# A change to a kernel

A Trainium2 kernel in raw Bass. Each change is traced through the code before it is run; then its result is given, and at the end why.

## The inputs

From the reference program:

~~~python
D_MODEL = 2048
BATCH = 1
SEQ = 256
DEPTH = 1
N_MIXERS = 2
N_HEADS = 16
HEAD_DIM = 128
N_KV_GROUPS = 4
HEADS_PER_GROUP = N_HEADS // N_KV_GROUPS
CMP_BLOCK = 32
CMP_STRIDE = 16
CMP_HIDDEN = 2 * HEAD_DIM
SEL_BLOCK = 64
SEL_TOPK = 16
WINDOW = 512
Q_BLOCK = 128
N_GATES = 3
KV_WIDTH = N_KV_GROUPS * HEAD_DIM
NSA_IN_COLS = N_HEADS * HEAD_DIM + 6 * KV_WIDTH + N_GATES * N_HEADS
REL_BUCKETS = 32
REL_MAX_DIST = 128
SSM_GROUP = 16
SSM_GROUPS = D_MODEL // SSM_GROUP
SSM_STATE = 64
D_FF = ((8 * D_MODEL + 2) // 3 + 255) // 256 * 256
N_NSA_LAYERS = (DEPTH + N_MIXERS - 1) // N_MIXERS
N_S5_LAYERS = DEPTH // N_MIXERS
RMS_EPS = 1e-6
NEG_INF = -1e30
FORCE_SCORE = 1e9
CHUNK = 64
MLSTM_HEADS = 8
MLSTM_WIDTH = D_MODEL
MLSTM_HEAD_DIM = MLSTM_WIDTH // MLSTM_HEADS
QK_CONV_WIDTH = 4
POOL_GROUPS = 4
POOL_WIDTH = D_MODEL // 2
POOL_GROUP_DIM = POOL_WIDTH // POOL_GROUPS
POOL_WINDOWS = (2, 4, 8, 16)
_drawn_inputs = setup_inputs
def setup_inputs(seed=0):
    out = dict(first_inputs(seed))
    for name, value in second_inputs(seed + 1).items():
        if name != "x":
            out[name + "_2"] = value
    return out
def setup_inputs(seed=0):
    import zlib
    import numpy as np
    out = dict(_drawn_inputs(seed))
    spreads = {}
    factors = {'mix_norm_g': 3.259,
     'cmp_pos_k': 7.917,
     'mlstm_i_bias_2': 64.0,
     'qk_conv_b_2': 8.0,
     'mlstm_norm_w_2': 3.088,
     'ffn_norm_g': 4.253,
     'cmp_pos_v': 2.715}
    for name, (base, spread) in spreads.items():
        noise = np.random.default_rng([zlib.crc32(name.encode()), seed]).standard_normal(out[name].shape)
        drawn = base * np.exp(spread * noise) if base else spread * noise
        out[name] = jnp.asarray(drawn.astype(out[name].dtype))
    for name, factor in factors.items():
        out[name] = (out[name] * factor).astype(out[name].dtype)
    return out
~~~

## The kernel

This version passes the check below. Parts that the changes do not touch are left out, as marked.

~~~python
import math
from contextlib import ExitStack, contextmanager
import numpy as np
import concourse.bass as bass
from concourse import mybir
F32 = mybir.dt.float32
F32R = mybir.dt.float32r
ACT = mybir.ActivationFunctionType
ALU = mybir.AluOpType
P = 128
S = 256
D = 2048
TT = S // P
KT = D // P
HEADS, GROUPS, DH = 16, 4, 128
HPG = HEADS // GROUPS
CB, CS = 32, 16
NC = (S - CB) // CS + 1
BUCKETS, MAX_DIST = 32, 128
FF = 5632
FKT = FF // P
# ... lines 22 to 27 left out
BLK, FT = 512, 4
HB, HT = BLK // 2, FT // 2
CC = 1024
NB = KT // 2
ND = FKT // 2
RING = 4
AHEAD = 3
NUP = FF // BLK
NML = 6 * NB
NMG = 3 * NB + NB // 2
# ... lines 38 to 40 left out
C_Q = C_VC + 4 * NB
C_OUT = C_Q + 4 * NB
C_UP = C_OUT + 4 * NB
C_DOWN = C_UP + 2 * NUP * NB
C_ML = C_DOWN + 4 * ND
C_MG = C_ML + 1 + 4 * NML
C_WO = C_MG + 4 * NMG
# ... lines 48 to 50 left out
B_OUT = B_Q + 2 * GROUPS
B_UP = B_OUT + 4
B_DOWN = B_UP + 2 * NUP
# ... lines 54 to 59 left out
PART, PARTS, HALF_ROWS = 16, 3, 64
STACK = HALF_ROWS + PARTS * PART
TRI = P + S
KC = 16
K1 = KC + S
O_SEL, O_CMP, O_WIN = 0, TRI, TRI + 32
PCOLS = O_WIN + TRI
Q_CONV, K_CONV, P_SC, P_W = 0, 20, 40, 42
P_HEAD = P_W + TT * PG
CUR = P_HEAD + max(POOLS)
# ... lines 70 to 75 stand in the diff
    return isinstance(gi, int) and gi == GROUPS - 1 and n == HPG - 1
class Pos:
    def __init__(self, base, i=0, n=0):
        if isinstance(i, int):
            base, i, n = base + i * n, 0, 0
        assert n % RING == 0
        self.base, self.i, self.n = base, i, n
    def at(self, j):
        return self.base + j if self.n == 0 else self.i * self.n + (self.base + j)
    def slot(self, j):
        return (self.base + j) % RING
    def lap(self, j):
        lap = (self.base + j) // RING
        return lap if self.n == 0 else self.i * (self.n // RING) + lap
    def exists(self, j):
        return self.n != 0 or self.base + j < CHUNKS
    def after_first_lap(self, j):
        return self.n != 0 or self.base + j >= RING
class Chain:
    def __init__(self, engine, done):
        self.engine, self.done, self.start, self.k, self.i, self.per = engine, done, 0, 0, 0, 0
    def link(self, instruction):
        self.k += 1
        instruction.then_inc(self.done, 1)
        base = self.start + self.k
        self.engine.wait_ge(self.done, base if isinstance(self.i, int) else self.i * self.per + base)
# ... lines 102 to 110 left out
def program(nc, d):
    ctx = ExitStack()
    def sb(name, shape, dt=F32, scope=ctx):
        return scope.enter_context(nc.sbuf_tensor(name, shape, dt))
    def sem(name):
        return ctx.enter_context(nc.semaphore(name))
    raw = [sb(f"raw{n}", [P, CC]) for n in range(RING)]
    w_hl = [sb(f"w_hl{n}", [P, 2, CC], F32R) for n in range(RING)]
# ... lines 119 to 129 stand in the diff
    with ExitStack() as s1:
        k_all = sb("k_all", [P, GROUPS, KC + 2 * S], scope=s1)
        v_sw = sb("v_sw", [P, 2, TT, GROUPS * DH], scope=s1)
        bias = sb("bias", [P, HEADS, S + TT * NC], scope=s1)
        gate = sb("gate", [P, HEADS, 3, TT], scope=s1)
# ... lines 135 to 152 left out
        with ExitStack() as s1c:
            o_lead = sb("o_lead", [P, 16], scope=s1c)
# ... lines 155 to 161 stand in the diff
            top = sb("top", [P, 3, TT], scope=s1c)
            ntop = sb("ntop", [P, 3, TT], scope=s1c)
            total = [sb(f"total{n}", [P, 3, TT], scope=s1c) for n in range(2)]
            share = [sb(f"share{n}", [P, 3, TT], scope=s1c) for n in range(2)]
    with ExitStack() as s2:
        f_lead = sb("f_lead", [P, 32], scope=s2)
# ... lines 168 to 174 stand in the diff
        ya_hl = sb("ya_hl", [P, KT, 2, S], F32R, scope=s3)
        yb_hl = sb("yb_hl", [P, 2 * len(POOLS), 2, S], F32R, scope=s3)
        with ExitStack() as s3a:
            cur = sb("cur", [P, CUR], scope=s3a)
            decay = sb("decay", [P, MH, TRI], scope=s3a)
# ... lines 180 to 201 left out
        with ExitStack() as s3b:
            m_hl = sb("m_hl", [P, KT, 2, S], F32R, scope=s3b)
# ... lines 204 to 209 stand in the diff
        post_row = sb("post_row", [P, D], scope=s4)
        post_sq = sb("post_sq", [P, TT, 4], scope=s4)
# ... lines 212 to 225 left out
    taken = sem("taken")
# ... lines 227 to 230 left out
    consts, ones_ready = sem("consts"), sem("ones_ready")
    dve_own, act_own, pool_own = sem("dve_own"), sem("act_own"), sem("pool_own")
    xh_ready, x_ready = sem("xh_ready"), sem("x_ready")
    sq_ready, stats_ready, stats_sum = sem("sq_ready"), sem("stats_ready"), sem("stats_sum")
# ... lines 235 to 243 left out
    pt_done, pt_ready, o_done, o_ready = sem("pt_done"), sem("pt_ready"), sem("o_done"), sem("o_ready")
    up_sig, ft_done, fh_ready, f_ready = sem("up_sig"), sem("ft_done"), sem("fh_ready"), sem("f_ready")
# ... lines 246 to 256 left out
    mn_var, mn_root, o_sig, zg_sig = sem("mn_var"), sem("mn_root"), sem("o_sig"), sem("zg_sig")
    yat_done = sem("yat_done")
    ya_made, yah_ready, ya_ready = sem("ya_made"), sem("yah_ready"), sem("ya_ready")
    ga_sig, gb_sig, mg_made, mgt_done, mh2_ready, m_ready = (
        sem("ga_sig"), sem("gb_sig"), sem("mg_made"), sem("mgt_done"), sem("mh2_ready"), sem("m_ready"))
    post_in, half_out, out_taken, out_squared = sem("post_in"), sem("half_out"), sem("out_taken"), sem("out_squared")
    first_out_ready, rows_copied = sem("first_out_ready"), sem("rows_copied")
    rows_in, hf_done = sem("rows_in"), sem("hf_done")
# ... lines 265 to 273 left out
    def rows(n, count=FT):
# ... lines 275 to 277 left out
    def flat(ap):
        return ap.rearrange("p a b -> p (a b)")
    def parts(at, j):
        w, whole = w_hl[at.slot(j)], raw[at.slot(j)][:, :]
        if at.n == 0 and at.at(j) in NARROW:
            both = w[:, :, :].rearrange("p a c -> p (a c)").rearrange("p (k a c) -> p k a c", k=KT, a=2)
            return both[:, :, 0, :], both[:, :, 1, :], whole.rearrange("p (k c) -> p k c", k=KT)
        return w[:, 0, :], w[:, 1, :], whole
    h_rows = h[:, :, :].rearrange("p k s -> p (k s)").rearrange("p (t d) -> p t d", t=TT)
    def row_block(n):
        return h_rows[:, :, n * BLK:(n + 1) * BLK]
    by_features = m_01[:, :].rearrange("p (f s) -> p f s", f=FT)
    def merge_set(b):
        return sets[(B_MG + b) % 2]
    def up_set(b):
        return sets[(B_UP + b) % 2][:, :].rearrange("p (t c) -> p t c", t=TT)
    def by_tokens(i, b):
# ... lines 295 to 305 left out
    def _(sp):
# ... lines 307 to 329 left out
        for t, q, ready, count in ((0, 0, y_ready, 1), (0, 1, y_ready, 2), (0, 2, y2_ready, 1), (0, 3, y2_ready, 2),
                                   (1, 0, y_ready, 3), (1, 1, y_ready, 4), (1, 2, y2_ready, 3), (1, 3, y_ready, 5)):
            sp.wait_ge(ready, count)
# ... lines 333 to 335 left out
    def _(pool):
        own = Chain(pool, pool_own)
        g = nc.gpsimd
        for dst, name in ((rel[0:BUCKETS, :], "rel"), (ohd[:, :], "ohd")):
# ... lines 340 to 347 stand in the diff
        pool.wait_ge(u_ready, 1)
        pool.dma_start(u_dram, u_row[:, :]).then_inc(u_out, 16)
        pool.wait_ge(u_out, 16)
        pool.dma_start(bias[:, :, 0:S], bass.AP(tensor=u_dram.tensor, offset=0,
                                              ap=[[1, P], [2 * S, HEADS], [1, S]])).then_inc(bias_in, 16)
# ... lines 353 to 357 left out
        def load_bias(gi):
            pool.dma_start(bias_g[:, :, :], bias[:, bass.ds(gi * HPG, HPG), :]).then_inc(bg_in, 16)
        def group(gi, first=False, last_group=False):
# ... lines 361 to 377 left out
        pool.wait_ge(x_ready, KT)
        pool.wait_ge(sq_ready, 4)
# ... lines 380 to 383 left out
        group(0, first=True)
# ... lines 385 to 388 left out
        for dst, name in ((causal, "causal"), (tri, "tri"), (g_bias[:, :], "g_bias"), (head_gain[:, :], "head_gain")):
# ... lines 390 to 398 left out
        with pool.Fori(1, 4) as i:
            pool.wait_ge(cur_free, i)
            g.tensor_copy(dec[:, :, :], decay[:, bass.ds(i * 2, 2), :]).then_inc(dec_ready, 1)
            pool.dma_start(cur[:, :], d["cur"][i]).then_inc(cur_in, 16)
        pool.wait_ge(chunks_done, C_WO)
        for dst, name in ((gain_row, "final"), (post_row, "post")):
            pool.dma_start(dst[:, :], bass.AP(tensor=d[name].tensor, offset=0, ap=[[0, P], [1, D]])).then_inc(post_in, 16)
# ... lines 406 to 409 left out
    def _(act):
        own = Chain(act, act_own)
        a = nc.scalar.activation
        def split(at, j):
# ... lines 414 to 419 left out
            a(high, whole, ACT.Copy).then_inc(hi_ready, 1)
        def take_cross(done, unit, src, dst):
            act.wait_ge(chunks_done, done)
            if not isinstance(unit, int) or unit > 0:
                act.wait_ge(taken, unit)
            a(dst, src, ACT.Copy).then_inc(crossed, 1)
        def splits(at, count, extras=None, unit=None, the_set=0):
            for j in range(count):
                split(at, j + AHEAD)
                if unit is not None and j == count // 2:
                    take_cross(at.at(j), unit, sums(the_set)[1], cross[:, :, :])
                if extras and j in extras:
                    extras[j]()
            if unit is not None:
                take_cross(at.at(count), unit + 1, sums(the_set + 1)[1], cross[:, :, :])
# ... lines 435 to 444 stand in the diff
        def square(dst, src, free, scale=1.0):
            if free is not None:
                act.wait_ge(stats_ready, free)
            return a(dst, src, ACT.Square, scale=scale)
        act.dma_start(gains[:, :, :], d["gains"]).then_inc(gains_in, 16)
# ... lines 450 to 461 left out
        a(w_hl[0][:, 0, 0:BLK], raw[0][:, 0:BLK], ACT.Copy).then_inc(hi_half, 1)
        operand(bass.ds(2, 1), MIX)
        operand(bass.ds(3, 1), MIX)
        a(w_hl[0][:, 0, BLK:], raw[0][:, BLK:], ACT.Copy).then_inc(hi_ready, 1)
# ... lines 466 to 468 left out
        def square_x(n):
            square(x_sq[n], h[:, 4 * n:4 * n + 4, :], None).then_inc(sq_ready, 1)
# ... lines 471 to 475 left out
        for n in range(2):
            def blk_high(n=n):
                act.wait_ge(blk_in_ready, 2 * n + 2)
                a(blk_hl[:, n, :, 0:GROUPS * NC], blk_in[:, :, :, :].rearrange("p l g c -> p l (g c)"),
                  ACT.Copy).then_inc(blk_h_ready, 1)
# ... lines 481 to 493 left out
        def exps(gi, n):
            act.wait_ge(masked, gi * HPG + (n + 1))
            pr = prob[n % 2]
            for b, t, lo, w in ((1, 0, O_SEL, P), (1, 1, O_SEL + P, S), (0, 0, O_CMP, NC),
                                (0, 1, O_CMP + 16, NC), (2, 0, O_WIN, P), (2, 1, O_WIN + P, S)):
                last = a(pr[:, lo:lo + w], pr[:, lo:lo + w], ACT.Exp, bias=ntop[:, b, t:t + 1],
                         accum_out=total[n % 2][:, b, t:t + 1])
            last.then_inc(exps_done, 1)
        def take_pt(gi, n):
            act.wait_ge(pt_done, gi * HPG + (n + 1))
# ... lines 504 to 509 left out
            a(prob_t[:, 1, :], m[3][:, 0:TRI], ACT.Copy).then_inc(pt_ready, 1)
# ... lines 511 to 528 left out
        def out_operand(n):
            block_operand(n, FFN, n + 1)
# ... lines 531 to 553 stand in the diff
                act.wait_ge(rms_ready, 2)
            for t in range(TT):
                last = a(f_a[:, t, :], up_set(0)[:, t, :], ACT.Sigmoid, scale=col(FFN, t))
            last.then_inc(up_sig, 1)
            splits(Pos(C_UP + NB, i, 2 * NB), NB)
# ... lines 559 to 578 stand in the diff
            last.then_inc(done, 1)
        def zg_sigmoid(i):
            at = ml_block(i, 5)[0]
            act.wait_ge(chunks_done, at.at(NB))
            token_sigmoid(i, 5, z_gate, zg_sig)
        def ya_high(i):
            act.wait_ge(yat_done, i + 1)
            for f in range(FT):
                kt = i * FT + f
                last = a(ya_hl[:, kt, 0, :], by_features[:, f, :], ACT.Copy, scale=head_gain[:, kt:kt + 1])
            last.then_inc(yah_ready, 1)
        def mlstm(i, first):
# ... lines 591 to 605 left out
            def yb_high():
                act.wait_ge(yb_made, i + 1)
                a(yb_hl[:, bass.ds(i * 2, 2), 0, :], t2[:, 2:4, :], ACT.Copy).then_inc(ybh_ready, 1)
# ... lines 609 to 625 left out
            def take_pmt(n):
                act.wait_ge(mpt_done, i * 2 + (n + 1))
                a(pm_t[:, :], m[1][:, 0:TRI], ACT.Copy).then_inc(mpt_ready, 1)
# ... lines 629 to 633 left out
            def head_roots():
                act.wait_ge(mn_var, i + 1)
                a(flat(head_sq[:, :, :]), flat(head_sq[:, :, :]), ACT.Sqrt).then_inc(mn_root, 1)
# ... lines 637 to 644 left out
        def merge_gate(at, b, dst, done):
            act.wait_ge(chunks_done, at.at(NB))
            for t in range(TT):
                last = a(dst[:, t, :], merge_set(b)[:, t * BLK:(t + 1) * BLK], ACT.Sigmoid, scale=col(PRE, t))
# ... lines 649 to 658 stand in the diff
            at = Pos(C_MG + NB, i, NMG)
# ... lines 660 to 666 left out
        def copy_rows(t, q):
            act.wait_ge(first_out_ready, t * 2 + q + 1)
            a(m[2 * t + q][:, :], piece(h_rows, t, q), ACT.Copy).then_inc(rows_copied, 1)
        def square_out(n, t):
            if n < 3:
                act.wait_ge(chunks_done, C_WO + (n + 1) * NB)
# ... lines 673 to 678 left out
            a(flat(sq[:, 2 * t:2 * t + 2, :]), sets[(B_WO + n) % 2][:, t * BLK:(t + 1) * BLK], ACT.Square,
              accum_out=post_sq[:, t, n:n + 1]).then_inc(out_squared, 1)
        def scale_out(t, q):
            a(piece(y_t, t, q), piece(y_t, t, q), ACT.Copy, scale=post[:, t:t + 1]).then_inc(y_scaled, 1)
# ... lines 683 to 703 left out
    def _(dve):
        own = Chain(dve, dve_own)
        v = nc.vector
        tt, stt = v.tensor_tensor, v.scalar_tensor_tensor
# ... lines 708 to 713 left out
        def splits(at, count, extras=None, urgent=None, half=None):
            for j in range(count):
                if urgent and j in urgent:
                    urgent[j]()
                split(at, j + AHEAD)
                if half and j == count // 2:
                    dve.wait_ge(chunks_done, at.at(count // 2))
                    half()
                if extras and j in extras:
                    extras[j]()
            dve.wait_ge(chunks_done, at.at(count))
# ... lines 725 to 731 left out
        def operand(kt, n, count, src=None):
            gain = gain2[:, kt] if n is None else gains[:, n, kt]
            dve.wait_ge(xh_ready, count)
            stt(x_hl[:, kt, 1, :], h[:, kt, :] if src is None else src, gain, x_hl[:, kt, 0, :].bitcast(F32),
                ALU.mult, ALU.subtract).then_inc(x_ready, 1)
        def variance(count, bank=0, width=S + TT):
# ... lines 738 to 768 left out
        def take(unit, the_set, no_cross, dst, norm, scale=None):
# ... lines 770 to 774 left out
        def take_block(at, unit, the_set, no_cross, dst, norm, scale=None, free=None, **steps):
# ... lines 776 to 782 left out
        def take_tokens(number, dsts, norm, width=BLK):
# ... lines 784 to 813 left out
        for n in range(2):
            def blk_input(n=n):
# ... lines 816 to 818 left out
                for half in range(2):
                    src = kv_c[:, n, :, :].rearrange("p g (c l) -> p l g c", l=CS)[:, :, :, half:half + NC]
# ... lines 821 to 827 left out
            def take_keys(half, n=n):
                unit = B_KV + 4 + 2 * n + half
                split_in_two = "p g (t s) -> p g t s"
                dst = k_all[:, half * HT:(half + 1) * HT, KC:].rearrange("p g (t n s) -> p g n t s", t=TT, n=2)[:, :, n, :, :]
# ... lines 832 to 841 left out
        tt(g_sig[:, ::-1], g_sig[:, ::-1], rms[0:3 * HEADS, MIX, 0:S], ALU.mult).then_inc(taken, 1)
# ... lines 843 to 869 left out
        def compressed():
# ... lines 871 to 877 stand in the diff
                last = tt(v_all[low, :], m[1][low, :], v_all[low, :], ALU.subtract)
            last.then_inc(kvc_ready, 1)
        def mask_scores(gi, n):
# ... lines 881 to 884 left out
            if not (isinstance(gi, int) and gi * HPG + n < 2):
                dve.wait_ge(pt_done, head - 1)
# ... lines 887 to 894 left out
            early, late = bias_g[:, n, P:S], bias_g[:, n, 0:S].rearrange(in_two, t=TT)
# ... lines 896 to 905 left out
            v.tensor_scalar(flat(ntop[:, :, :]), flat(top[:, :, :]), -1.0, None, ALU.mult).then_inc(masked, 1)
# ... lines 907 to 916 left out
        def make_parts(gi, n):
# ... lines 918 to 928 left out
            tt(part[1], pr_c, part[0].bitcast(F32), ALU.subtract).then_inc(parts_ready, 1)
        def take_head(gi, n):
# ... lines 931 to 933 left out
            src = m[1][:, 0:S].rearrange(halves, t=TT)[:, :, ::-1]
# ... lines 935 to 937 left out
            tt(low, src, high.bitcast(F32), ALU.subtract).then_inc(o_ready, 1)
# ... lines 939 to 955 left out
                       extras=heads_out(gi), urgent=softmaxes(gi))
# ... lines 957 to 965 stand in the diff
            block_operands(n, FFN, KT + n * FT)
        def first_out():
            dve.wait_ge(rows_in, 16)
            dve.wait_ge(chunks_done, C_OUT + 14)
            out_block(0)
        def row_variance():
            dve.wait_ge(rows_squared, 4)
            sums = rtmp[:, S:S + TT]
            own.link(v.tensor_reduce(sums, ffn_sq[:, :, :], mybir.AxisListType.X, ALU.add))
            own.link(v.tensor_scalar(sums, sums, 1.0 / D, EPS, ALU.mult, ALU.add))
# ... lines 976 to 992 stand in the diff
                dve.wait_ge(up_sig, i + 1)
# ... lines 994 to 999 stand in the diff
                last = stt(f_b[:, t, :], up_set(1)[:, t, :], col(FFN, t), f_a[:, t, :], ALU.mult, ALU.mult)
            last.then_inc(taken, 1)
        up(0, True)
# ... lines 1003 to 1015 stand in the diff
            own.link(tt(rtmp[:, :], rms[:, FINAL, :], rms[:, FINAL, :], ALU.mult))
# ... lines 1017 to 1019 left out
        def z_silu_tokens(i):
            dve.wait_ge(zg_sig, i + 1)
            dve.wait_ge(o_sig, i + 1)
# ... lines 1023 to 1036 left out
        def mlstm(i, first):
            at, number = ml_block(i, 0)
            the_set = ml_set(i, 0)
            no_cross = NO_CROSS_ML + 3 * i
            if first:
                splits(at, NB, {1: lambda: down_operands(3)} | final_squares(3, 3) | {6: lambda: variance(3, 2), 7: second_variance}, half=lambda: summed(
                    t1[:, 0:2, :], number, the_set, NO_CROSS_ML).then_inc(taken, 1))
                summed(t1[:, 2:4, :], number + 1, the_set + 1, NO_CROSS_ML).then_inc(taken, 1)
                dve.wait_ge(taken, number + 2)
# ... lines 1046 to 1097 left out
            def twice(k):
                src, dst, d = window_sums[k], window_sums[k + 1], 1 << k
# ... lines 1100 to 1113 left out
            def yb_low():
                dve.wait_ge(ybh_ready, i + 1)
                kts = bass.ds(i * 2, 2)
# ... lines 1117 to 1183 left out
            def head_norms():
                dve.wait_ge(mn_root, i + 1)
                dve.wait_ge(o_sig, i + 1)
# ... lines 1187 to 1196 left out
        for i in range(1, 4):
            mlstm(i, False)
# ... lines 1199 to 1209 stand in the diff
            splits(Pos(C_MG + 3 * NB, i, NMG), NB // 2)
            dve.wait_ge(gb_sig, i + 1)
            tt(flat(m_b[:, :, :]), merge_set(1)[:, :], flat(m_b[:, :, :]), ALU.mult).then_inc(taken, 1)
            dve.wait_ge(taken, i * 2 + (B_MG + 2))
            tt(m_t[:, :, :], m_t[:, :, :], m_b[:, :, :], ALU.add).then_inc(mg_made, 1)
# ... lines 1215 to 1235 left out
            stt(piece(y_t, t, q), piece(y_t, t, q), post[:, t:t + 1], rows, ALU.mult, ALU.add).then_inc(y_ready, 1)
        def first_rows(n):
# ... lines 1238 to 1244 stand in the diff
        splits(last_block, NB - RING, takes_out(2) | {3: first_squares})
        for j in range(NB - RING, NB - AHEAD):
# ... lines 1247 to 1263 left out
    def _(pe):
        mm = nc.tensor.matmul
        def await_set(number):
            if isinstance(number, int):
                if number > 1:
                    pe.wait_ge(taken, number - 1)
            else:
                pe.wait_ge(taken, number - 1)
# ... lines 1272 to 1319 left out
        def unit(at, j0, number, the_set, n, ready, hl, emit, steps, first_wait=None):
# ... lines 1321 to 1324 left out
            for j in range(n):
                kts = range(4 * j, 4 * j + 4)
# ... lines 1327 to 1330 left out
        def gemm_tokens(at, the_set, n=NB, ready=None, hl=x_hl, steps=None):
            for j in range(n):
                kts = (2 * j, 2 * j + 1)
                chunk(at, j, ready(kts[1]) if ready else None, lambda: block_tokens(at, j, sets[the_set % 2], hl, kts, j == 0))
                if steps and j in steps:
                    steps[j]()
        def gemm(at, number, the_set, n=NB, ready=None, hl=x_hl, emit=(unit_features, unit_features), steps=None,
                 first_wait=None):
# ... lines 1339 to 1348 left out
        def operand_ready(count):
            return lambda kt: (x_ready, count + kt + 1)
# ... lines 1351 to 1430 left out
        def scores(gi, n):
# ... lines 1432 to 1435 left out
            if real(gi, n - 3):
                pe.wait_ge(o_ready, gi * HPG + (n - 2))
# ... lines 1438 to 1443 left out
        def transposes(gi, n):
# ... lines 1445 to 1449 left out
            tr = nc.tensor.transpose
# ... lines 1451 to 1457 stand in the diff
            pe.wait_ge(pt_ready, gi * HPG + (n + 1))
            if n + 2 < HPG:
                pe.wait_ge(masked, gi * HPG + (n + 3))
            if real(gi, n - 1):
                pe.wait_ge(o_ready, gi * HPG + n)
# ... lines 1463 to 1482 left out
        gemm(Pos(C_Q), B_Q, B_Q, steps={2: hidden, 5: compressed}, first_wait=(taken, B_VC + 1))
# ... lines 1484 to 1488 left out
        await_set(B_OUT)
        at, slot = Pos(C_OUT), 0
        for block_no, j0, count in ((0, 0, 6), (1, 0, 6), (0, 6, 2), (1, 6, 2)):
            for j in range(j0, j0 + count):
                kts = (2 * j, 2 * j + 1)
                if (block_no, j) == (1, 0):
                    await_set(B_OUT + 1)
# ... lines 1496 to 1500 left out
        def back_by_features(src, done):
            for f in range(FT):
# ... lines 1503 to 1549 stand in the diff
            pe.wait_ge(mpt_ready, i * 2 + 2)
            pe.wait_ge(yb_made, i + 1)
            back_by_features(hn, yat_done)
        def mlstm(i, first):
            at, number = ml_block(i, 0)
            def norms():
# ... lines 1556 to 1562 stand in the diff
            def gate_inputs():
                pe.wait_ge(gates_normed, 1)
                for t in range(TT):
                    last = nc.tensor.transpose(m[3][:, t * 2 * MH:(t + 1) * 2 * MH], g_fm[:, t * P:(t + 1) * P],
                                               ident[0:2 * MH, 0:2 * MH])
# ... lines 1568 to 1588 left out
            gemm(ml_block(i, 1)[0], ml_block(i, 1)[1], ml_set(i, 1),
                 steps={1: gate_inputs, 3: mixed, 4: forget_sums, 5: g_rows} if first else {4: mixed})
# ... lines 1591 to 1613 left out
            def head_values(n):
# ... lines 1615 to 1622 left out
                mm(out[:, MD:2 * MD], pm_t[:, S:TRI], vm[:, 1, c], start=False, stop=True).then_inc(mh_done, 1)
            await_set(ml_block(i, 4)[1])
            gemm_tokens(ml_block(i, 4)[0], ml_set(i, 4),
                        steps={1: lambda: head_scores(0), 3: lambda: head_transposes(0), 4: lambda: head_values(0),
                               5: lambda: head_scores(1), 7: lambda: head_transposes(1)})
            await_set(ml_block(i, 5)[1])
            gemm_tokens(ml_block(i, 5)[0], ml_set(i, 5), steps={1: lambda: head_values(1)})
# ... lines 1630 to 1640 stand in the diff
                    (NB // 2, yb_hl, lambda kt: (yb_ready, kt // 2 + 1)))):
                if first and b == 0:
                    pe.wait_ge(o_sig, 4)
                elif b < 2:
                    pe.wait_ge(taken, i * 2 + (B_MG - 1 + b))
                else:
# ... lines 1647 to 1653 stand in the diff
            merge(i, False)
        for n in range(4):
# ... lines 1656 to 1660 left out
            at, out = Pos(C_WO + n * NB), sets[(B_WO + n) % 2]
            for j in range(NB if n < 3 else NB - RING):
# ... lines 1663 to 1670 stand in the diff
        last.then_inc(half_out, 1)
        for j in range(NB - RING, NB):
            half_tokens(at, j, out, m_hl, (2 * j, 2 * j + 1), 1, j == NB - 1).then_inc(chunks_done, 1)
# ... lines 1674 to 1711 left out
    first = halves(part[0])[0].reshape(2, NB // 2, P, CC).transpose(1, 0, 2, 3).reshape(NB, P, CC)
# ... lines 1713 to 1730 left out
    at = 0
# ... lines 1732 to 1782 left out
~~~

## The check

Each version is built for the chip and then run in the instruction-level simulator with its race detector on. The run must end, and the outputs must be finite and agree with the reference within bounds. A version can fail by a data race, a semaphore race, a deadlock, NaN or inf, wrong values, a read of memory that it has not written, or a refusal by the build. The simulator fills memory that was never written with NaN and refuses most reads of bytes that still belong to an earlier tile.

## Change 1, to the kernel above

~~~diff
--- before.py
+++ after.py
@@ -70,6 +70,8 @@
 MIX, FFN, FINAL, PRE = range(4)
 WARM_UP = 14
 ATT_SLOTS = 12
+QUARTERS = 4
+Q = P // QUARTERS
 def real(gi, n):
     return n < HPG and (not isinstance(gi, int) or gi * HPG + n >= 0)
 def last_head(gi, n):
@@ -119,11 +121,14 @@
     x_hl = sb("x_hl", [P, KT, 2, S], F32R)
     h = sb("h", [P, KT, S])
     ident = sb("ident", [P, P])
+    ident_r = sb("ident_r", [P, P], F32R)
     ones = sb("ones", [P, P])
     gains = sb("gains", [P, 4, KT])
     gain2 = sb("gain2", [P, KT])
     stat = sb("stat", [P, 2, S])
-    sq = sb("sq", [P, FT, S])
+    with ExitStack() as early:
+        sq = sb("sq", [P, FT, S], scope=early)
+    turn = sb("turn", [P, FT, S])
     cross = sb("cross", [P, HT, S])
     rms = sb("rms", [P, 4, S + TT])
     rtmp = sb("rtmp", [P, S + TT])
@@ -155,7 +160,7 @@
             o_hl = sb("o_hl", [P, HEADS, 2, S], F32R, scope=s1c)
             prob = [sb(f"prob{n}", [P, PCOLS], scope=s1c) for n in range(2)]
             prob_t = sb("prob_t", [P, 2, TRI], scope=s1c)
-            prob_hl = sb("prob_hl", [P, P], scope=s1c)
+            prob_hl = sb("prob_hl", [P, P], F32R, scope=s1c)
             prob_ct = sb("prob_ct", [STACK, S], F32R, scope=s1c)
             hid_v = [prob[f][:, 0:GROUPS * STACK] for f in range(2)]
             bias_g = sb("bias_g", [P, HPG, S + TT * NC], scope=s1c)
@@ -168,7 +173,9 @@
         ffn_sq = f_lead[:, 0:TT * 4].rearrange("p (t n) -> p t n", t=TT)
         f_hl = sb("f_hl", [P, FKT, 2, S], F32R, scope=s2)
         f_a = sb("f_a", [P, TT, BLK], scope=s2)
-        f_b = sb("f_b", [P, TT, BLK], scope=s2)
+        with ExitStack() as up_only:
+            f_b = sb("f_b", [P, TT, BLK], scope=up_only)
+        down_turn = sb("down_turn", [P, FT, S], scope=s2)
         f_squares = f_a[:, :, :].rearrange("p t c -> p (t c)").rearrange("p (f s) -> p f s", f=FT)
     with ExitStack() as s3:
         ya_lead = sb("ya_lead", [P, 32], scope=s3)
@@ -204,6 +211,7 @@
             m_a = sb("m_a", [P, TT, BLK], scope=s3b)
             m_b = sb("m_b", [P, TT, BLK], scope=s3b)
             m_t = sb("m_t", [P, TT, BLK], scope=s3b)
+            m_turn = sb("m_turn", [P, FT, S], scope=s3b)
     with ExitStack() as s4:
         y_t = sb("y_t", [P, TT, D], scope=s4)
         gain_row = sb("gain_row", [P, D], scope=s4)
@@ -340,8 +348,9 @@
             pool.dma_start(dst, d[name]).then_inc(rel_in, 16)
         own.link(g.memset(rel[BUCKETS:BUCKETS + 1, :], 1.0))
         own.link(g.memset(ident[:, :], 0.0))
-        g.affine_select(out=ident[:, :], in_=ident[:, :], compare_op=ALU.not_equal, fill=1.0, base=0,
-                        pattern=[[-1, P]], channel_multiplier=1).then_inc(consts, 1)
+        own.link(g.affine_select(out=ident[:, :], in_=ident[:, :], compare_op=ALU.not_equal, fill=1.0, base=0,
+                                 pattern=[[-1, P]], channel_multiplier=1))
+        g.tensor_copy(ident_r[:, :], ident[:, :]).then_inc(consts, 1)
         pool.wait_ge(chunks_done, 2)
         for dst, name in ((w2[:, :, :, :], "w2"), (pos[:, :, :], "pos"), (valid[:, :], "valid")):
             pool.dma_start(dst, d[name]).then_inc(small_in, 16)
@@ -435,10 +444,10 @@
         def operand(kt, n, src=None):
             gain = gain2[:, kt] if n is None else gains[:, n, kt]
             a(x_hl[:, kt, 0, :], h[:, kt, :] if src is None else src, ACT.Copy, scale=gain).then_inc(xh_ready, 1)
-        def block_operand(n, gain, count):
+        def block_operand(n, gain, count, src=turn):
             act.wait_ge(hf_done, count)
             for f in range(FT):
-                operand(bass.ds(n * FT + f, 1), gain, by_features[:, f:f + 1, :])
+                operand(bass.ds(n * FT + f, 1), gain, src[:, f:f + 1, :])
         def root(n, count, cols=slice(0, S + TT)):
             act.wait_ge(var_ready, count)
             a(rms[:, n, cols], rtmp[:, cols], ACT.Sqrt).then_inc(rms_ready, 1)
@@ -531,23 +540,23 @@
         def row_squares(n):
             act.wait_ge(taken, B_OUT + n + 1)
             if n == 0:
-                act.wait_ge(stats_ready, 1)
+                act.wait_ge(stats_sum, 1)
             else:
                 act.wait_ge(rows_squared, n)
-            for t in range(TT):
-                last = a(flat(sq[:, 2 * t:2 * t + 2, :]), row_block(n)[:, t, :], ACT.Square, accum_out=ffn_sq[:, t, n:n + 1])
+            for t, spare in enumerate((stat, cross)):
+                last = a(flat(spare[:, :, :]), row_block(n)[:, t, :], ACT.Square, accum_out=ffn_sq[:, t, n:n + 1])
             last.then_inc(rows_squared, 1)
         splits(Pos(C_OUT), 2 * NB, attentions(3, ATT_SLOTS + 1))
-        splits(Pos(C_OUT + 2 * NB), NB, {0: lambda: out_operand(0), 2: lambda: row_squares(0), 4: lambda: out_operand(1),
-                                         6: lambda: row_squares(1)})
-        splits(Pos(C_OUT + 3 * NB), NB, {2: lambda: out_operand(2), 4: lambda: row_squares(2)})
+        splits(Pos(C_OUT + 2 * NB), NB, {0: lambda: row_squares(0), 2: lambda: out_operand(0), 4: lambda: row_squares(1),
+                                         6: lambda: out_operand(1)})
+        splits(Pos(C_OUT + 3 * NB), NB, {2: lambda: row_squares(2), 4: lambda: out_operand(2)})
         def up_high(i):
             act.wait_ge(ft_done, i + 1)
-            a(f_hl[:, bass.ds(i * FT, FT), 0, :], by_features, ACT.Copy).then_inc(fh_ready, 1)
+            a(f_hl[:, bass.ds(i * FT, FT), 0, :], turn[:, :, :], ACT.Copy).then_inc(fh_ready, 1)
         def up(i, first):
             at = Pos(C_UP, i, 2 * NB)
-            splits(at, NB, {2: lambda: out_operand(3), 3: lambda: row_squares(3), 6: lambda: root(FFN, 2, slice(S, S + TT))} if first else
-                   {2: lambda: up_high(i - 1)})
+            splits(at, NB, {2: lambda: row_squares(3), 3: lambda: out_operand(3), 6: lambda: root(FFN, 2, slice(S, S + TT))} if first else
+                   {4: lambda: up_high(i - 1)})
             act.wait_ge(chunks_done, at.at(NB))
             act.wait_ge(taken, i * 2 + B_UP)
             if first:
@@ -559,20 +568,22 @@
         up(0, True)
         with act.Fori(1, NUP) as i:
             up(i, False)
+        def block_turned(n):
+            return down_turn if n < 3 else by_features
         def down_operand(n):
-            block_operand(n, None, 4 + n + 1)
+            block_operand(n, None, 4 + n + 1, block_turned(n))
         def down_squares(n):
             act.wait_ge(x_ready, 2 * KT + FT * (n + 1))
             if n == 0:
                 act.wait_ge(rows_squared, 4)
-            square(sq[:, :, :], by_features, 1 + 2 * n).then_inc(sq_ready, 1)
+            square(sq[:, :, :], block_turned(n)[:, :, :], 1 + 2 * n).then_inc(sq_ready, 1)
             for f in range(FT):
                 kt = n * FT + f
-                last = square(f_squares[:, f, :], by_features[:, f, :], None, gains[:, FINAL, kt:kt + 1])
+                last = square(f_squares[:, f, :], block_turned(n)[:, f, :], None, gains[:, FINAL, kt:kt + 1])
             last.then_inc(sq_ready, 1)
         for n in range(4):
-            splits(Pos(C_DOWN + n * ND), ND, {2: lambda: up_high(NUP - 1)} if n == 0 else
-                   {2: lambda n=n: down_operand(n - 1), 4: lambda n=n: down_squares(n - 1)})
+            splits(Pos(C_DOWN + n * ND), ND, {4: lambda: up_high(NUP - 1)} if n == 0 else
+                   {4: lambda n=n: down_operand(n - 1), 6: lambda n=n: down_squares(n - 1)})
         def token_sigmoid(i, b, dst, done):
             for t in range(TT):
                 last = a(dst[:, t, :], by_tokens(i, b)[:, t, :], ACT.Sigmoid, scale=col(PRE, t))
@@ -649,10 +660,10 @@
             last.then_inc(done, 1)
         def merged_high(i):
             act.wait_ge(mgt_done, i + 1)
-            a(m_hl[:, bass.ds(i * FT, FT), 0, :], by_features, ACT.Copy).then_inc(mh2_ready, 1)
+            a(m_hl[:, bass.ds(i * FT, FT), 0, :], m_turn[:, :, :], ACT.Copy).then_inc(mh2_ready, 1)
         def merge(i, first):
             at = Pos(C_MG, i, NMG)
-            splits(at, NB, {0: lambda: zg_sigmoid(3), 3: lambda: ya_high(3)} if first else {2: lambda: merged_high(i - 1)})
+            splits(at, NB, {0: lambda: zg_sigmoid(3), 3: lambda: ya_high(3)} if first else {4: lambda: merged_high(i - 1)})
             if first:
                 act.wait_ge(ya_ready, 4)
             merge_gate(at, 0, m_a, ga_sig)
@@ -871,7 +882,7 @@
             dve.wait_ge(kvc_sum, 1)
             v.tensor_copy(k_all[:, :, 0:NC], m[0][:, 0:GROUPS * NC].rearrange("p (g c) -> p g c", g=GROUPS))
             v_all = v_c[:, :, :].rearrange("p g d -> p (g d)")
-            v.memset(prob_hl[:, :], 0.0)
+            v.memset(prob_hl[:, :].bitcast(F32), 0.0)
             own.link(v.tensor_copy(v_all, m[1][0:STACK, :]))
             for t in range(TT):
                 low = slice(t * HALF_ROWS + 2 * PART, t * HALF_ROWS + 3 * PART)
@@ -957,9 +968,32 @@
         def add_rows(unit, n):
             dst = row_block(n)
             tt(dst, sets[unit % 2][:, :].rearrange("p (t c) -> p t c", t=TT), dst, ALU.add).then_inc(taken, 1)
-        def block_operands(n, gain, count):
+        def quarter(dst, src, a):
+            turn_to = dst[:, :, :].rearrange("p f (t q i) -> p t f q i", t=TT, q=QUARTERS)
+            parts_of = src.rearrange("p t (f q j) -> p t f q j", f=FT, q=QUARTERS)
+            for b in range(QUARTERS):
+                last = v.transpose(turn_to[b * Q:(b + 1) * Q, :, :, a, :], parts_of[a * Q:(a + 1) * Q, :, :, b, :])
+            return last
+        def turns(dst, src, done, ready, steps=(0, 1, 2, 3), free=None):
+            def step(quarters):
+                if 0 in quarters:
+                    dve.wait_ge(*ready)
+                    if free is not None:
+                        dve.wait_ge(*free)
+                for a in quarters:
+                    last = quarter(dst, src, a)
+                if QUARTERS - 1 in quarters:
+                    last.then_inc(done, 1)
+            return {s: lambda s=s: step([a for a in range(QUARTERS) if steps[a] == s]) for s in steps}
+        def block_operands(n, gain, count, src=turn):
             for f in range(FT):
-                operand(bass.ds(n * FT + f, 1), gain, count + FT, by_features[:, f:f + 1, :])
+                operand(bass.ds(n * FT + f, 1), gain, count + FT, src[:, f:f + 1, :])
+        def turned_rows(n, number, steps):
+            if number == B_OUT:
+                free = (x_ready, KT + FT * n) if n > 0 else None
+            else:
+                free = (x_ready, 2 * KT + FT * n) if n > 0 else None
+            return turns(turn if number == B_OUT else down_turn, row_block(n), hf_done, (taken, number + n + 1), steps, free)
         def out_block(n):
             add_rows(B_OUT + n, n)
         def out_operands(n):
@@ -976,17 +1010,20 @@
             v.reciprocal(sums, sums).then_inc(var_ready, 1)
         splits(Pos(C_OUT), 2 * NB, heads_out(3, ATT_SLOTS + 1) | {14: first_out}, softmaxes(3, ATT_SLOTS))
         out_block(1)
-        splits(Pos(C_OUT + 2 * NB), NB, {1: lambda: out_operands(0), 5: lambda: out_operands(1)})
+        splits(Pos(C_OUT + 2 * NB), NB, turned_rows(0, B_OUT, (0, 0, 1, 1)) | {3: lambda: out_operands(0)}
+               | turned_rows(1, B_OUT, (4, 4, 5, 5)) | {7: lambda: out_operands(1)})
         out_block(2)
-        splits(Pos(C_OUT + 3 * NB), NB, {3: lambda: out_operands(2)})
+        splits(Pos(C_OUT + 3 * NB), NB, turned_rows(2, B_OUT, (0, 1, 2, 3)) | {5: lambda: out_operands(2)})
         out_block(3)
         def up_low(i):
             dve.wait_ge(fh_ready, i + 1)
             kts = bass.ds(i * FT, FT)
-            tt(f_hl[:, kts, 1, :], by_features, f_hl[:, kts, 0, :].bitcast(F32), ALU.subtract).then_inc(f_ready, 1)
+            tt(f_hl[:, kts, 1, :], turn[:, :, :], f_hl[:, kts, 0, :].bitcast(F32), ALU.subtract).then_inc(f_ready, 1)
+        def turned_up(i):
+            return turns(turn, f_b[:, :, :], ft_done, (taken, i * 2 + (B_UP + 2)))
         def up(i, first):
-            splits(Pos(C_UP, i, 2 * NB), NB, {2: lambda: out_operands(3), 5: row_variance} if first else
-                   {3: lambda: up_low(i - 1)})
+            splits(Pos(C_UP, i, 2 * NB), NB, turned_rows(3, B_OUT, (0, 0, 1, 1)) | {3: lambda: out_operands(3), 5: row_variance} if first else
+                   turned_up(i - 1) | {5: lambda: up_low(i - 1)})
             if first:
                 dve.wait_ge(rms_ready, 2)
             def gated():
@@ -994,6 +1031,7 @@
                 for t in range(TT):
                     last = stt(f_a[:, t, :], up_set(0)[:, t, :], col(FFN, t), f_a[:, t, :], ALU.mult, ALU.mult)
                 last.then_inc(taken, 1)
+            dve.wait_ge(*((x_ready, 2 * KT) if first else (f_ready, i)))
             splits(Pos(C_UP + NB, i, 2 * NB), NB, {1: gated})
             dve.wait_ge(taken, i * 2 + (B_UP + 1))
             for t in range(TT):
@@ -1003,13 +1041,13 @@
         with own.loop(1, NUP, 0) as i:
             up(i, False)
         def down_operands(n):
-            block_operands(n, None, 2 * KT + n * FT)
+            block_operands(n, None, 2 * KT + n * FT, down_turn if n < 3 else by_features)
         def final_squares(j, first):
             return {first: lambda: add_squares(sq, 0, 5 + 2 * j, j == 0),
                     first + 1: lambda: add_squares(f_squares, 1, 6 + 2 * j, j == 0)}
         for n in range(4):
-            splits(Pos(C_DOWN + n * ND), ND, {3: lambda n=n: down_operands(n - 1)} | final_squares(n - 1, 5) if n else
-                   {3: lambda: up_low(NUP - 1)})
+            splits(Pos(C_DOWN + n * ND), ND, turned_rows(n - 1, B_DOWN, (0, 1, 2, 3)) | {5: lambda n=n: down_operands(n - 1)} | final_squares(n - 1, 7)
+                   if n else turned_up(NUP - 1) | {5: lambda: up_low(NUP - 1)})
             add_rows(B_DOWN + n, n)
         def second_variance():
             dve.wait_ge(rms_ready, 3)
@@ -1199,11 +1237,15 @@
         def merged_low(i):
             dve.wait_ge(mh2_ready, i + 1)
             kts = bass.ds(i * FT, FT)
-            tt(m_hl[:, kts, 1, :], by_features, m_hl[:, kts, 0, :].bitcast(F32), ALU.subtract).then_inc(m_ready, 1)
+            tt(m_hl[:, kts, 1, :], m_turn[:, :, :], m_hl[:, kts, 0, :].bitcast(F32), ALU.subtract).then_inc(m_ready, 1)
+        def turned_merge(i, steps=(0, 1, 2, 3)):
+            return turns(m_turn, m_t[:, :, :], mgt_done, (mg_made, i + 1), steps)
         def merge(i, first):
             splits(Pos(C_MG, i, NMG), NB, {0: lambda: z_silu_tokens(3), 1: lambda: ya_product(3), 4: lambda: ya_low(3)}
-                   if first else {3: lambda: merged_low(i - 1)})
+                   if first else turned_merge(i - 1) | {5: lambda: merged_low(i - 1)})
             splits(Pos(C_MG + NB, i, NMG), NB)
+            if not first:
+                dve.wait_ge(m_ready, i)
             splits(Pos(C_MG + 2 * NB, i, NMG), NB)
             dve.wait_ge(ga_sig, i + 1)
             tt(flat(m_t[:, :, :]), merge_set(0)[:, :], flat(m_a[:, :, :]), ALU.mult).then_inc(taken, 1)
@@ -1238,7 +1280,7 @@
             dve.wait_ge(post_in, 32)
             for t, q in (((0, 0), (0, 1)), ((1, 0), (1, 1)), ((0, 2), (0, 3)), ((1, 2), (1, 3)))[n]:
                 first_layer_out(t, q)
-        splits(Pos(C_WO), NB, {3: lambda: merged_low(3)} | {4 + n: lambda n=n: first_rows(n) for n in range(4)})
+        splits(Pos(C_WO), NB, turned_merge(3, (0, 0, 1, 1)) | {3: lambda: merged_low(3)} | {4 + n: lambda n=n: first_rows(n) for n in range(4)})
         splits(Pos(C_WO + NB), NB, takes_out(0))
         splits(Pos(C_WO + 2 * NB), NB, takes_out(1))
         last_block = Pos(C_WO + 3 * NB)
@@ -1451,7 +1493,7 @@
             for b, o in ((2, O_SEL), (3, O_WIN)):
                 for k in range(3):
                     tr(m[b][:, k * P:(k + 1) * P], pr[:, o + k * P:o + (k + 1) * P], ident[:, :])
-            tr(m[2][0:STACK, TRI:BLK], prob_hl[:, 0:STACK], ident[:, :]).then_inc(pt_done, 1)
+            tr(m[2][0:STACK, TRI:BLK].bitcast(F32R), prob_hl[:, 0:STACK], ident_r[:, :]).then_inc(pt_done, 1)
         def values(gi, n):
             if n == 0:
                 pe.wait_ge(vg_ready, gi + 1)
@@ -1503,47 +1545,24 @@
                 for t in range(TT):
                     last = nc.tensor.transpose(by_features[:, f, t * P:(t + 1) * P], src[:, t, f * P:(f + 1) * P], ident[:, :])
             last.then_inc(done, 1)
-        def rows_by_features(unit, count):
-            pe.wait_ge(taken, unit + 1)
-            return back_by_features(row_block(count % 4), hf_done)
-        def out_by_features(n):
-            if n == 0:
-                pe.wait_ge(o_ready, HEADS)
-            else:
-                pe.wait_ge(x_ready, KT + FT * n)
-            rows_by_features(B_OUT + n, n)
-        out_by_features(0)
         await_set(B_OUT + 2)
-        gemm_tokens(Pos(C_OUT + 2 * NB), B_OUT + 2, hl=o_hl, steps={3: lambda: out_by_features(1)})
+        gemm_tokens(Pos(C_OUT + 2 * NB), B_OUT + 2, hl=o_hl)
         await_set(B_OUT + 3)
-        gemm_tokens(Pos(C_OUT + 3 * NB), B_OUT + 3, hl=o_hl, steps={1: lambda: out_by_features(2)})
-        def up_by_features(i):
-            pe.wait_ge(taken, i * 2 + (B_UP + 2))
-            if isinstance(i, int) and i == 0:
-                pe.wait_ge(x_ready, 2 * KT)
-            else:
-                pe.wait_ge(f_ready, i)
-            back_by_features(f_b, ft_done)
+        gemm_tokens(Pos(C_OUT + 3 * NB), B_OUT + 3, hl=o_hl)
         def up(i, first):
             await_set(i * 2 + B_UP)
-            gemm_tokens(Pos(C_UP, i, 2 * NB), B_UP, ready=operand_ready(KT) if first else None,
-                        steps={1: lambda: out_by_features(3)} if first else {1: lambda: up_by_features(i - 1)})
+            gemm_tokens(Pos(C_UP, i, 2 * NB), B_UP, ready=operand_ready(KT) if first else None)
             await_set(i * 2 + (B_UP + 1))
             gemm_tokens(Pos(C_UP + NB, i, 2 * NB), B_UP + 1)
         up(0, True)
         with pe.Fori(1, NUP) as i:
             up(i, False)
-        def down_by_features(n):
-            if n == 0:
-                pe.wait_ge(f_ready, NUP)
-            else:
-                pe.wait_ge(x_ready, 2 * KT + FT * n)
-                pe.wait_ge(sq_ready, 4 + 2 * n)
-            rows_by_features(B_DOWN + n, 4 + n)
+        def last_down_by_features():
+            pe.wait_ge(taken, B_DOWN + 4)
+            back_by_features(row_block(3), hf_done)
         for n in range(4):
             await_set(B_DOWN + n)
-            gemm_tokens(Pos(C_DOWN + n * ND), B_DOWN + n, ND, (lambda kt: (f_ready, kt // FT + 1)) if n == 0 else None, f_hl,
-                        {1: (lambda: up_by_features(NUP - 1)) if n == 0 else (lambda n=n: down_by_features(n - 1))})
+            gemm_tokens(Pos(C_DOWN + n * ND), B_DOWN + n, ND, (lambda kt: (f_ready, kt // FT + 1)) if n == 0 else None, f_hl)
         def ya_by_features(i):
             pe.wait_ge(ya_made, i + 1)
             pe.wait_ge(mp_ready, i * 2 + 2)
@@ -1556,7 +1575,7 @@
                 stats(0, 2, 9)
                 stats(1, 3, 9)
             gemm(at, number, ml_set(i, 0), ready=operand_ready(2 * KT) if first else None,
-                 steps={0: lambda: down_by_features(3), 5: norms} if first else {2: lambda: ya_by_features(i - 1)}, first_wait=None if first else (o_sig, i))
+                 steps={0: last_down_by_features, 5: norms} if first else {2: lambda: ya_by_features(i - 1)}, first_wait=None if first else (o_sig, i))
             if first:
                 await_set(B_ML + 2)
                 narrow(Pos(C_ML + NB), sets[(B_ML + 2) % 2])
@@ -1630,11 +1649,6 @@
         mlstm(0, True)
         for i in range(1, 4):
             mlstm(i, False)
-        def merged_by_features(i):
-            pe.wait_ge(mg_made, i + 1)
-            if not (isinstance(i, int) and i == 0):
-                pe.wait_ge(m_ready, i)
-            back_by_features(m_t, mgt_done)
         def merge(i, first):
             for b, (n, hl, ready) in enumerate((
                     (NB, x_hl, None), (NB, x_hl, None), (NB, ya_hl, lambda kt: (ya_ready, kt // FT + 1)),
@@ -1647,7 +1661,7 @@
                     pe.wait_ge((ga_sig, gb_sig)[b - 2], i + 1)
                 steps = None
                 if b == 0:
-                    steps = {2: lambda: ya_by_features(3)} if first else {1: lambda: merged_by_features(i - 1)}
+                    steps = {2: lambda: ya_by_features(3)} if first else None
                 gemm_tokens(Pos(C_MG + b * NB, i, NMG), B_MG + b, n, ready, hl, steps)
         merge(0, True)
         with pe.Fori(1, 4) as i:
@@ -1663,8 +1677,6 @@
                 kts = (2 * j, 2 * j + 1)
                 wait = (m_ready, kts[1] // FT + 1) if n == 0 else None
                 chunk(at, j, wait, lambda: block_tokens(at, j, out, m_hl, kts, j == 0))
-                if n * NB + j == 1:
-                    merged_by_features(3)
         for j in range(NB - RING, NB):
             pe.wait_ge(lo_ready, at.at(j) + 1)
             last = half_tokens(at, j, out, m_hl, (2 * j, 2 * j + 1), 0, j == NB - 1)
~~~

### Trace

1. Hunks in order.
- Constants `QUARTERS`, `Q`=32.
- `ident_r` F32R, 512 B. `sq` closed in `early`, so `turn` takes its bytes.
- `prob_hl` becomes F32R.
- `f_b` is scoped `up_only`, so `down_turn` takes its bytes. `m_turn` is added, 4096 B.
- Pool: the select is linked, then a copy makes `ident_r`, with `consts` on the copy.
- ACT: sources become `turn`/`down_turn`/`m_turn`. Row squares dump into `stat` and `cross`. Steps move.
- DVE: `quarter`, `turns`, `turned_rows`, `turned_up`, `turned_merge`, and waits on `x_ready`, `f_ready`, `m_ready`.
- PE: all turning removed except `last_down_by_features` and the `ya` one. The `prob_hl` transpose runs in F32R.

2. Space, bytes per partition. Base: raw 16384, w_hl 32768, x_hl 32768, h 16384, ident/ident_r/ones 1536, gains 256, gain2 64, stat 2048, sq/turn 4096, cross 2048, rms 4128, rtmp 1032, giving 113512. s2: 128+90112+4096+4096=98432. s3 with s3b: 128+32768+16384+32768+12288+4096=98432, taking four entries in `POOLS`. Each total is 211944, against about 212,800: about 850 B remain. s1 and s3a are partly left out; they grow by 512 B only.

3. Is the quarter transpose the right map? `turn_to[b*32.., t, f, a, i]` from `parts_of[a*32.., t, f, b, j]`. The Trainium skill's VectorE page says this engine transposes 32x32 blocks. Each of the 8 (t,f) blocks gives dst[b*32+j, f, t*128+a*32+i] = src[a*32+i, t, f*128+b*32+j]. That is the full transpose over a,b in 0..3. Both sides have three free dims with inner step 1 and one SBUF input. Source and destination never overlap.

4. `turns` keys: (0,0,1,1) gives step 0 with a=0,1 and step 1 with a=2,3; `s=s` binds. In the second out block, keys 0,1,3,4,5,7 are distinct and below 8. Down uses 0..3, 5, 7, 8 of 22 steps.

5. Progress in the out blocks. DVE finishes turn 0 at step 1 (`hf_done`=1); ACT step 2 reads it; DVE step 3 takes the low half. Turn 1: DVE steps 4,5, ACT 6, DVE 7. DVE's split at step j needs ACT's split at step j, which is issued before ACT's extra. ACT's row squares wait for `taken` B_OUT+1 and B_OUT+2, both made before or on entry. Block 2: DVE 0..3, ACT 4, DVE 5. Up(0): DVE 0,1, ACT 3, DVE 3. PE's chunk 6 needs `x_ready` KT+14, but no split by step 3 needs chunk 6 done. No cycle.

6. Reuse of `turn`. Turn n waits `x_ready` KT+4n, which follows DVE's low halves; these waited for `xh_ready`, so ACT has read too. Up(1) overwrites after `x_ready` 2*KT was waited for in up(0). For up(i), i≥2, up(i-1) waited for `f_ready` i-1. `f_b` is ready at `taken` 2(i-1)+B_UP+2, exactly after up(i-1)'s second take. The new `f_b` write comes after `f_ready` i, whose chain goes through `ft_done` i. At i=10, the last loop trip, the same arithmetic holds, and down 0 turns block 10.

7. `turn` over `sq`: does `down_squares(0)` hit live bytes? It waits `x_ready` 2*KT+4, reached after DVE's `up_low(10)`; ACT's split waits also sit behind PE chunks that needed `f_ready` 11. Ordered.

8. Reuse of `down_turn`. `turned_rows(n)` waits only on `x_ready` 2*KT+4n, yet ACT's `down_squares` reads the buffer after that count. The old PE wait on `sq_ready` 4+2n is gone. However, DVE runs `final_squares(n-1, 7)` with counts 5+2j and 6+2j in the previous block, before the next turn. The body of `add_squares` is left out; it takes the same `sq_ready` counts, and it must wait to read `sq` and `f_squares`. With j=0, count 6 covers ACT's two increments after 4. That carries the order.

9. Block 3 goes by PE: `taken` B_DOWN+4, then `hf_done` 8. Increments 1..7 are DVE's. ACT waited for 7 before `xh_ready`, DVE waited for that, and `taken` B_DOWN+4 came later, so PE's increment cannot precede the seventh. Nobody reads `by_features` between attention and here, so the dropped bank waits lose nothing.

10. `x_hl` overwrites once had PE behind `hf_done`. Now ACT writes at down step 4, but its split for chunk j+3 reuses a slot freed by `chunks_done` far past C_UP. In the out phase the same holds past C_Q.

11. `row_squares` outputs: 512 floats into `stat` and `cross`, both 512. `stats_sum` 1 follows PE's read of the first statistics as the name is used (its line is left out). `cross` was last read before `taken` reached B_OUT. DVE rewrites `stat` only after `rows_squared` 4 in `row_variance`. `ffn_sq` overlays s1; `taken` B_OUT+1 follows chunk C_OUT+14, behind the last scores.

12. `prob_hl` in F32R. The memset goes through a F32 view of zeros. `part[0].bitcast(F32)` in `make_parts` already treats parts as rounded values, though the lines forming `part` are left out. Input, identity and output are all F32R, and TRI:BLK is 128 columns, inside the bank. `ident_r` is written after the linked select, before `consts`. GpSimd touches only SBUF there. Values already rounded should pass unchanged.

13. Merge. Turn i-1 waits `mg_made` i; `m_turn`'s earlier readers ended at `m_ready` i-1, waited for in merge(i-1). `m_t` is rewritten after `m_ready` i. In C_WO, DVE ends at step 1 and `merged_low(3)` is at 3; PE needs `m_ready` 4 at j=6. ACT's step for it is left out. `m_turn` overlays s3a, whose users ended before merge(1): DVE has waited for `ga_sig` and the chunks.

14. Do s3a loads land in `down_turn` while it is live? The Pool wait is left out. `f_hl` sits below and is read by PE's last down chunks, which need splits that ACT and DVE issue after their last reads of `down_turn`, so a wait serving `f_hl` also covers it.

15. No fault found. The riskiest new access is DVE overwriting `down_turn` while ACT squares it, closed by `final_squares(n - 1, 7)` before the next turn. Remaining doubt: the thin margin and the F32R transpose. The forecast is a pass.

Verdict before the run: it passes the check (chance of passing: 80 in 100).

### Result

The version passed the check. It also gave the right result on a Trainium2 chip.

## Why change 1 passed

A near version failed with a data race:

~~~text
RaceCondition: Single-core race (core 0)
WRITE(turn) without proper synchronization with prior op READ(turn) which is DVE instruction #550, but this WRITE is only synchronized with DVE instructions through #547.
[cut]
~~~

From that version to this one (the hunks that bear on the fault; 7 others are left out):

~~~diff
--- before.py
+++ after.py
@@ -968,15 +969,18 @@
             dst = row_block(n)
             tt(dst, sets[unit % 2][:, :].rearrange("p (t c) -> p t c", t=TT), dst, ALU.add).then_inc(taken, 1)
-        def quarter(src, a):
+        def quarter(dst, src, a):
+            turn_to = dst[:, :, :].rearrange("p f (t q i) -> p t f q i", t=TT, q=QUARTERS)
             parts_of = src.rearrange("p t (f q j) -> p t f q j", f=FT, q=QUARTERS)
             for b in range(QUARTERS):
                 last = v.transpose(turn_to[b * Q:(b + 1) * Q, :, :, a, :], parts_of[a * Q:(a + 1) * Q, :, :, b, :])
             return last
-        def turns(src, done, ready, steps=(0, 1, 2, 3)):
+        def turns(dst, src, done, ready, steps=(0, 1, 2, 3), free=None):
             def step(quarters):
                 if 0 in quarters:
                     dve.wait_ge(*ready)
+                    if free is not None:
+                        dve.wait_ge(*free)
                 for a in quarters:
-                    last = quarter(src, a)
+                    last = quarter(dst, src, a)
                 if QUARTERS - 1 in quarters:
                     last.then_inc(done, 1)
@@ -986,5 +990,9 @@
                 operand(bass.ds(n * FT + f, 1), gain, count + FT, src[:, f:f + 1, :])
         def turned_rows(n, number, steps):
-            return turns(row_block(n), hf_done, (taken, number + n + 1), steps)
+            if number == B_OUT:
+                free = (x_ready, KT + FT * n) if n > 0 else None
+            else:
+                free = (x_ready, 2 * KT + FT * n) if n > 0 else None
+            return turns(turn if number == B_OUT else down_turn, row_block(n), hf_done, (taken, number + n + 1), steps, free)
         def out_block(n):
             add_rows(B_OUT + n, n)
@@ -1024,4 +1032,5 @@
                     last = stt(f_a[:, t, :], up_set(0)[:, t, :], col(FFN, t), f_a[:, t, :], ALU.mult, ALU.mult)
                 last.then_inc(taken, 1)
+            dve.wait_ge(*((x_ready, 2 * KT) if first else (f_ready, i)))
             splits(Pos(C_UP + NB, i, 2 * NB), NB, {1: gated})
             dve.wait_ge(taken, i * 2 + (B_UP + 1))
@@ -1229,11 +1238,13 @@
             dve.wait_ge(mh2_ready, i + 1)
             kts = bass.ds(i * FT, FT)
-            tt(m_hl[:, kts, 1, :], turn[:, :, :], m_hl[:, kts, 0, :].bitcast(F32), ALU.subtract).then_inc(m_ready, 1)
+            tt(m_hl[:, kts, 1, :], m_turn[:, :, :], m_hl[:, kts, 0, :].bitcast(F32), ALU.subtract).then_inc(m_ready, 1)
         def turned_merge(i, steps=(0, 1, 2, 3)):
-            return turns(m_t[:, :, :], mgt_done, (mg_made, i + 1), steps)
+            return turns(m_turn, m_t[:, :, :], mgt_done, (mg_made, i + 1), steps)
         def merge(i, first):
             splits(Pos(C_MG, i, NMG), NB, {0: lambda: z_silu_tokens(3), 1: lambda: ya_product(3), 4: lambda: ya_low(3)}
                    if first else turned_merge(i - 1) | {5: lambda: merged_low(i - 1)})
             splits(Pos(C_MG + NB, i, NMG), NB)
+            if not first:
+                dve.wait_ge(m_ready, i)
             splits(Pos(C_MG + 2 * NB, i, NMG), NB)
             dve.wait_ge(ga_sig, i + 1)
~~~

The easy break is reuse of `turn`. DVE transposes one block into it, ACT copies a high half from it, and DVE reads it again in `block_operands` before the next block is written. `free = (x_ready, KT + FT * n) if n > 0 else None` keeps this right: for block 1 it waits for KT + 4, the completion of all four low-half operations, and each of those had waited for ACT's `xh_ready`.

The near version had no `free`, so it waited only for `taken`. Its message names a write of `turn` and an earlier DVE read, #550, while the writer was synchronized only through #547. The pair is likely a block's low-half read and the next block's transpose; the message does not name the writer.

The rule comes from the message, and the VectorE page agrees in kind: DVE program order alone does not stand for completion. This version also adds `(x_ready, 2 * KT) if first else (f_ready, i)` in `up` and `dve.wait_ge(m_ready, i)` in `merge`, before the buffers are turned again. `down_turn` has its own `free` for DVE's reads. ACT's later squares are covered by the counts of `final_squares(n - 1, 7)`, whose `add_squares` body is left out.

The trace in hindsight. The forecast was right. Step 6 decided it: `x_ready` KT+4n before each turn, `x_ready` 2*KT before `up(1)`, and `f_ready` i-1 for the later trips. Step 8 closed the ACT reader of `down_turn`, and step 13 closed `m_turn`.

Some closures rested on left-out lines: step 8 on the body of `add_squares`, step 11 on the meaning of `stats_sum`, step 12 on how `part` is formed, step 13 on the sizes under `s3a`, and step 14 on the Pool wait. Step 9's claim about `by_features` also covers unprinted code.

The build and the pass settle the space and the F32R transpose in the simulator. The separate chip run gave the right result too.

To carry over. When transposes move from PE to DVE and one SBUF buffer is refilled block after block, check that each refill waits for a completion count covering every reader of the previous block, the readers on DVE itself included.
